# A change to a kernel

A Trainium2 kernel in raw Bass. Each change is traced through the code before it is run; then its result is given, and at the end why.

## The inputs

From the reference program:

~~~python
D_MODEL = 1024
BATCH = 1
SEQ = 256
DEPTH = 2
GRID_W = 64
NA_HEADS = 8
NA_HEAD_DIM = 64
NA_WIDTH = NA_HEADS * NA_HEAD_DIM
NA_WIN_R = 8
NA_WIN_C = 16
DA_HEADS = 4
DA_HEAD_DIM = 64
DA_V_DIM = 2 * DA_HEAD_DIM
DA_WIDTH = DA_HEADS * DA_V_DIM
MIX_WIDTH = NA_WIDTH + DA_WIDTH
IN_COLS = 4 * NA_WIDTH + 4 * DA_WIDTH
Q_BLOCK = 128
T5_BUCKETS = 32
T5_MAX_EXACT = 8
T5_MAX_DIST = 128
NORM_EPS = 1e-6
SUBLN_EPS = 1e-5
N_A_LAYERS = DEPTH // 2
N_B_LAYERS = DEPTH - N_A_LAYERS
POOL_WINDOWS = (2, 4, 8, 16)
N_POOL_GROUPS = len(POOL_WINDOWS)
POOL_GROUP = D_MODEL // N_POOL_GROUPS
HEAD_DIM = 128
N_HEADS = D_MODEL // HEAD_DIM
MOBA_BLOCK = 256
MOBA_TOPK = 3
Q_CHUNK = 64
D_FF = ((8 * D_MODEL // 3 + 255) // 256) * 256
ROPE_THETA = 10000.0
EPS = 1e-6
N_SUBLAYERS = 3
N_MOD = 3 * N_SUBLAYERS
MACARON_WEIGHT = 0.5
_drawn_inputs = setup_inputs
def setup_inputs(seed=0):
    out = dict(first_inputs(seed))
    for name, value in second_inputs(seed + 1).items():
        if name != "x":
            out[name + "_2"] = value
    return out
def setup_inputs(seed=0):
    import zlib
    import numpy as np
    out = dict(_drawn_inputs(seed))
    spreads = {}
    factors = {'norm_g': 5.13,
     'na_rpb': 4.675,
     'subln_g': 8.0,
     'final_g': 4.998,
     'kv_norm_2': 5.571,
     'k_norm_2': 8.0,
     'q_norm_2': 8.0}
    for name, (base, spread) in spreads.items():
        noise = np.random.default_rng([zlib.crc32(name.encode()), seed]).standard_normal(out[name].shape)
        drawn = base * np.exp(spread * noise) if base else spread * noise
        out[name] = __import__('jax').numpy.asarray(drawn.astype(out[name].dtype))
    for name, factor in factors.items():
        out[name] = (out[name] * factor).astype(out[name].dtype)
    return out
~~~

## The kernel

This version passes the check below. Parts that the changes do not touch are left out, as marked.

~~~python
import math
from contextlib import ExitStack
import numpy as np
import concourse.bass as bass
from concourse import mybir
ALU = mybir.AluOpType
ACT = mybir.ActivationFunctionType
AX = mybir.AxisListType
F32 = mybir.dt.float32
F32R = mybir.dt.float32r
P = 128
D = 1024
T = 256
NT = T // P
KC = D // P
DEPTH = 2
HEADS_NA, DH_NA = 8, 64
HEADS_DA, DV_DA = 4, 128
# ... lines 19 to 22 left out
NH, DH = 8, 128
UNIT = 2048
LOW_PIECE = 512
RAW, RING = 6, 4
BIASES = 2
EPS, SUB_EPS = 1e-6, 1e-5
NEG = -1e30
N_VEC = 20
QUIET = (("pool", ("up", 0, 1)), ("kv", ("up", 1, 0)))
# ... lines 32 to 37 stand in the diff
POOL_UP_FIRST = {(0, 0): (1, 2), (0, 1): (1, 2)}
POOL_KV = (0, 3)
POOL_OUT = (0, 1)
POOL_Q = (0,)
POOL_O = (0, 1, 2)
POOL_DOWN = (1, 3, 5, 7)
JOB_BANKS = (4, 5, 6)
ADA_BANK = 7
W_IN_ORDER = (2048, 2560, 3072, 0, 512, 1024, 3584, 1536)
IN_GROUPS = (("q", "b"), ("k", "b"), ("v", "b"), ("q", "a"), ("k", "a"), ("v", "a"), ("g", "b"), ("g", "a"))
class Signals:
# ... lines 49 to 51 left out
    def sem(self, kind):
        if kind not in self.sems:
            self.sems[kind] = self.ctx.enter_context(self.nc.semaphore(kind))
        return self.sems[kind]
    def inc(self, kind, *key):
        self.count[kind] = self.count.get(kind, 0) + 1
        assert (kind, key) not in self.seen, (kind, key)
        self.seen[kind, key] = self.count[kind]
        return self.sem(kind), 1
    def same(self, kind, key, other, other_key):
        self.seen[kind, key] = (other, self.seen[other, other_key])
    def at(self, kind, *key):
        assert not self.known or (kind, key) in self.known, (kind, key)
        value = self.known.get((kind, key), 1)
        if isinstance(value, tuple):
            kind, value = value
        return self.sem(kind), value
# ... lines 69 to 76 left out
    units, first = [], {}
    def column_groups(name, w, groups):
        first[name] = len(units)
# ... lines 80 to 84 left out
        first[name] = len(units)
# ... lines 86 to 89 left out
        column_groups(("up", layer, i), ffn_in[layer, i],
                      [((g * GC, (g + 1) * GC), (DFF + g * GC, DFF + (g + 1) * GC)) for g in range(NG)])
        row_pairs(("down", layer, i), ffn_out[layer, i])
    for layer in range(DEPTH):
# ... lines 94 to 118 left out
def program(nc, known, x_in, w_in, w_out, ffn_in, ffn_out, pool_w, w_kv, w_q, w_o, ada_w, kv_ada_w,
            norm_cols, ada_b_cols, c_cols, na_bias, t5_bias, lam_rows, sub_cols, qk_rows,
            pool_cols, rope, causal, window_weights, identity, out):
    units, first = weight_units(w_in, w_out, ffn_in, ffn_out, pool_w, w_kv, w_q, w_o)
# ... lines 123 to 129 left out
    for layer in range(DEPTH):
# ... lines 131 to 146 left out
    for v, half in HALVES:
# ... lines 148 to 154 left out
        for a, b, wait in ((*QUIET[0], 3), (*QUIET[1], 1), (("up", 0, 0), ("up", 0, 0), 3)):
# ... lines 156 to 162 left out
        for layer in range(DEPTH):
# ... lines 164 to 169 left out
    with ExitStack() as ctx:
        S = Signals(ctx, nc, known.get("signals", {}))
        job_bank, acc_bank = Banks(known.get("jobs", {})), Banks(known.get("accs", {}))
# ... lines 173 to 181 left out
        hn = sb("hn", [P, NT, D])
        h_hi = sb("h_hi", [P, KC, T], F32R)
        h_lo = sb("h_lo", [P, KC, T], F32R)
        row = sb("row", [P, D])
# ... lines 186 to 189 left out
        ccol = sb("ccol", [P, 3, KC])
# ... lines 191 to 194 left out
        stat = sb("stat", [P, 64])
        minus_half = sb("minus_half", [P, 2 * NH])
# ... lines 197 to 201 left out
        qk_stage = hn[:, :, 0:512]
# ... lines 203 to 205 left out
        with ExitStack() as one:
            qT = {b: sb(f"q{b}T", [P, 4, T], where=one) for b in "ab"}
            kT = {b: sb(f"k{b}T", [P, 4, T], where=one) for b in "ab"}
            vv = {b: sb(f"v{b}", [P, NT, 512], where=one) for b in "ab"}
            gg = {b: sb(f"g{b}", [P, NT, 512], where=one) for b in "ab"}
# ... lines 211 to 224 left out
        with ExitStack() as three:
            x_hat01 = sb("x_hat01", [P, NT, D], where=three)
# ... lines 227 to 234 left out
        ps = ctx.enter_context(nc.psum_tensor("ps", [P, 8, 512], F32))
# ... lines 236 to 238 left out
        x_in_sem = [ctx.enter_context(nc.semaphore(f"x_loaded{t}")) for t in range(NT)]
        first_in = ctx.enter_context(nc.semaphore("first_constants_loaded"))
# ... lines 241 to 248 left out
        N_FIRST, N_CONST = 16 * len(first_consts), 16 * len(consts)
        def bank(b, n=1):
            return ps[:, b:b + n, :].rearrange("p b c -> p (b c)")
        def st(i, n=1):
            return stat[:, i:i + n]
        NORMS = {"a0": (0, None), "a1": (1, None), "f00": (3, (0, 1)), "pool": (4, (3, 4)),
                 "f01": (5, (6, 7)), "kv": (9, (9, 10)), "f10": (6, (11, 12)), "moba": (7, (14, 15)),
                 "f11": (8, (17, 18))}
        pool_units = set()
        for layer in range(DEPTH):
            pool_units |= {first["in", layer] + k for k in POOL_IN}
            pool_units |= {first["out", layer] + k for k in POOL_OUT}
# ... lines 261 to 267 stand in the diff
        assert not pool_units & shared_units
        Q_K_T = {6: 0, 8: 1, 17: 3, 20: 4}
        DA_SCORES, DA_DIFF, DA_PT, DA_OUT = (10, 13, 16, 19), (12, 15, 18, 21), (14, 17, 20, 23), (15, 18, 21, 24)
        NA_PAIRS = HEADS_NA // 2
        NA_SCORES, NA_PT, NA_OUT = (21, 23, 25, 27), (24, 26, 28, 30), (25, 27, 29, 31)
        GATE_AT = {"b": group_end(6), "a": group_end(7)}
        YT_AT = {29: 0, 31: 1}
        def short_work(layer, s):
            work = [("ada_reduce", half) for half in sum_step.get((layer, s - 1), [])]
# ... lines 277 to 303 left out
        def norm_cols_of(name):
            col, vecs = NORMS[name]
            if vecs is None:
                return gcols[:, col, :], None
            return mods[:, vecs[1], :], mods[:, vecs[0], :]
# ... lines 309 to 311 left out
        def _(sp):
            sp.dma_start(x[:, 0, :], x_in[0:P, :]).then_inc(x_in_sem[0], 16)
            for u in range(NU):
                if u >= RAW:
                    sp.wait_ge(*S.at("unit_used", u - RAW))
                parts = units[u]
                into = raw[:, u % RAW, :].rearrange("p (k n) -> p k n", k=parts[0].shape[1])
                at = 0
                for part in parts:
# ... lines 321 to 329 stand in the diff
                    if j >= ADA_RING:
                        sp.wait_ge(*S.at("ada_used", j - ADA_RING))
                    part, pair = divmod(j, HALF_SLOTS)
                    w, col = vec_src[part // 2]
# ... lines 334 to 337 left out
            for t in range(NT):
                sp.wait_ge(*S.at("x_ready", "end", t))
# ... lines 340 to 346 left out
        def _(pool):
            pool.memset(minus_half[:], -0.5).then_inc(*S.inc("minus_half_ready"))
            pool.wait_ge(*S.at("minus_half_ready"))
            def rsqrt(at, n, *key):
                pool.wait_ge(*S.at("mean_ready", *key))
                pool.tensor_tensor(st(at, n), st(at, n), minus_half[:, 0:n], ALU.pow).then_inc(
                    *S.inc("rsqrt_ready", *key))
# ... lines 354 to 370 left out
            def link(ins):
                n = S.count.get("pool_chain", 0)
                ins.then_inc(*S.inc("pool_chain", n))
                pool.wait_ge(S.sem("pool_chain"), n + 1)
            def rope_keys(g):
                pool.wait_ge(*S.at("kv_copied", g))
                pool.wait_ge(*S.at("trig_ready"))
                for t in range(NT):
                    src = qk[:, t, g * 512:(g + 1) * 512].rearrange("p (h d) -> p h d", d=DH)
# ... lines 380 to 394 left out
                    if t == 0:
                        pool.wait_ge(*S.at("rsqrt_ready", "k", g))
                    pool.tensor_tensor(dst, dst, st(48 + 8 * g + 4 * t, 4).unsqueeze(2).broadcast_to([P, 4, DH]),
                                       ALU.mult).then_inc(*S.inc("roped", "k", g, t))
            def low_parts(name, upto=None):
                u0 = first[name]
                n = {"in": 16, "up": 2 * NG, "down": NG, "k": 8, "q": 4, "o": 4}[name[0]]
                for u in range(u0, u0 + n if upto is None else u0 + upto + 1):
                    low(u)
            def norm(name, last=None):
                for t in range(NT):
                    rsqrt(t, 1, name, t)
                    if t == 0:
# ... lines 408 to 414 stand in the diff
                    if column_fill(s):
                        low_parts(("in", layer), column_fill(s))
            low(first["up", 0, 0])
            for t in range(NT):
                rsqrt(t, 1, "fin", t)
                rsqrt(2 + t, 1, "f00", t)
                if t == 0:
                    low(first["up", 0, 0] + 1)
                    low(first["up", 0, 0] + 2)
# ... lines 424 to 461 left out
        def _(act):
            done = [0]
            def fill(upto):
                while done[0] <= min(upto, NU - 1):
                    u = done[0]
                    act.wait_ge(raw_in[u % RAW], raw_value(u))
                    if u >= RING:
                        act.wait_ge(*S.at("unit_used", u - RING))
                    act.activation(w_hi[:, u % RING, :], raw[:, u % RAW, :], ACT.Copy).then_inc(
                        *S.inc("w_hi_ready", u))
                    done[0] += 1
            def norm_stat(name, t, squares=hn):
                act.wait_ge(*S.at("x_ready", name, t))
                act.activation(squares[:, t, :], x[:, t, :], ACT.Square, accum_out=st(t)).then_inc(
                    *S.inc("squares_ready", name, t))
            def norm_scale(name, t, into=hn):
                act.wait_ge(*S.at("rsqrt_ready", name, t))
                act.wait_ge(*S.at("squares_ready", name, t))
                act.activation(into[:, t, :], x[:, t, :], ACT.Copy, scale=st(t)).then_inc(
                    *S.inc("x_hat_ready", name, t))
            def high_part(name, t, half, kind="xT_done"):
                act.wait_ge(*S.at(*((kind,) if name == "o" else ("h_staged",)), name, t, half))
                b = job_bank[kind, name, t, half]
                hi, _ = half_of(name, half)
                act.activation(hi[:, :, t * P:(t + 1) * P], bank(b).rearrange("p (k c) -> p k c", k=4),
                               ACT.Copy).then_inc(*S.inc("h_hi_ready", name, t, half))
            def stage_second(name, t, scale, shift, part, kind="xT_done"):
                b = job_bank[kind, name, t, 1]
                if part == 0:
                    act.wait_ge(*S.at(kind, name, t, 1))
                for k in (2 * part, 2 * part + 1):
                    kk = 4 + k
                    block_ = bank(b)[:, k * P:(k + 1) * P]
                    ins = act.activation(block_, block_, ACT.Identity, scale=scale[:, kk:kk + 1],
                                         bias=shift[:, kk:kk + 1] if shift is not None else 0.0)
                if part == 1:
                    ins.then_inc(*S.inc("staged_second", name, t))
                    S.same("h_staged", (name, t, 1), "staged_second", (name, t))
            def high_halves(name, t, scale, shift, between=None):
                stage_second(name, t, scale, shift, 0)
                high_part(name, t, 0)
                if between:
                    fill(between)
                stage_second(name, t, scale, shift, 1)
                high_part(name, t, 1)
            def norm_front(name, t):
                return lambda: norm_stat(name, t), lambda: norm_scale(name, t)
            def norm(name, last, front=norm_front):
                scale, shift = norm_cols_of(name)
                for part in front(name, 0):
                    part()
                fill(last + 1)
                if name == "a0":
                    act.wait_ge(first_in, N_FIRST)
                if name == "kv":
                    fill(last + 2)
                if shift is not None:
                    act.wait_ge(*S.at("mod_ready", NORMS[name][1][1]))
                high_halves(name, 0, scale, shift, last + 2 if name == "f11" else None)
                fill(last + 3)
                stat, scaled = front(name, 1)
                stat()
                fill(last + 4)
                scaled()
                high_halves(name, 1, scale, shift)
            def copy_pT(into, b, width, *key):
                act.wait_ge(*S.at("pT_done", *key))
                act.activation(into, bank(b)[:, 0:width], ACT.Copy).then_inc(*S.inc("pT_ready", *key))
            def row_copy(name, into=row):
                for half in range(2):
                    b = job_bank["row", name, half]
                    act.wait_ge(*S.at("row_done", name, half))
                    act.activation(into[:, half * 512:half * 512 + 512], bank(b), ACT.Copy).then_inc(
                        *S.inc("row_ready", name, half))
            def exps(s, w, rs, *key):
                for t in range(NT):
                    ins = act.activation(pr1[:, w, t, :], lg1[:, s, t, :], ACT.Exp, bias=st(rs + 2 + t), scale=-1.0,
                                         accum_out=st(rs + t))
                ins.then_inc(*S.inc("exp_ready", *key))
            def load_bias(i):
                if i >= len(heads_one):
                    return
                layer, kind, h = heads_one[i]
                act.dma_start(bias1[:, i % BIASES], na_bias[layer, h] if kind == "na" else t5_bias[h]).then_inc(
                    bias_in[i % BIASES], 16)
# ... lines 547 to 553 stand in the diff
                        key = ("da", layer, i)
                        copy_pT(pT1[:, i % 2].rearrange("p k q -> p (k q)"), job_bank[("pT", *key)], 512, *key)
                    elif what == "na_pT":
                        for h in (2 * i, 2 * i + 1):
                            key = ("na", layer, h)
                            copy_pT(pT1[:, h % 2].rearrange("p k q -> p (k q)"), job_bank[("pT", *key)], 512, *key)
                    elif what == "da_out":
# ... lines 561 to 566 left out
                        for t in range(NT):
                            ins = act.activation(row[:, t * P:(t + 1) * P], bank(b)[:, t * P:(t + 1) * P], ACT.Square,
                                                 scale=st(52 + NT * i + t), accum_out=st(44 + NT * i + t))
# ... lines 570 to 578 left out
                            exps(h % 2, h % 4, na_stat(h), "na", layer, h)
                    elif what == "da_scores":
                        for m in range(2):
                            act.wait_ge(*S.at("row_max_ready", "da", layer, i, m))
# ... lines 583 to 591 stand in the diff
                    act.wait_ge(*S.at("lambda_dots"))
                    act.activation(lamt[:, :, 2:4], lamt[:, :, 0:2], ACT.Exp).then_inc(*S.inc("lambda_exp"))
                    load_bias(0)
                    load_bias(1)
                for s in range(32):
                    for g in range(8):
                        if s == group_end(g):
# ... lines 599 to 614 stand in the diff
                o = first["out", layer]
                fill(o + 3)
                for t in range(NT):
                    high_part(("y", layer), t, 0, "yT_done")
            fill(first["up", 0, 0])
# ... lines 620 to 622 left out
            def final_front(name, t):
                def stat():
                    final_stat(name, t)
                def scaled():
# ... lines 627 to 629 left out
                    act.activation(hn[:, t, :], hn[:, t, :], ACT.Copy, scale=st(2 + t)).then_inc(
# ... lines 631 to 634 left out
            def final_stat(name, t):
                act.wait_ge(*S.at("x_ready", "fin", t))
                if t:
                    act.wait_ge(*S.at("squares_ready", "f00", 0))
                act.activation(squares_of_x, x[:, t, :], ACT.Square, accum_out=st(t)).then_inc(
                    *S.inc("squares_ready", "fin", t))
                act.wait_ge(*S.at("xg_ready", t))
                act.activation(squares_of_xg, hn[:, t, :], ACT.Square, accum_out=st(2 + t)).then_inc(
                    *S.inc("squares_ready", name, t))
            def copy_kT(s):
                if s in K_T:
                    g = K_T[s]
                    for pair in range(2):
# ... lines 648 to 650 left out
                        act.activation(kvT[:, h0:h0 + 2, :].rearrange("p h c -> p (h c)"), bank(b), ACT.Copy).then_inc(
                            *S.inc("kT_ready", g, pair))
            def ffn(layer, i):
                name = ("up", layer, i)
                u0 = first[name]
                def high_act(g):
                    act.wait_ge(*S.at("actT_done", name, g))
                    b = job_bank["actT", name, g]
                    act.activation(a_hi[:, 2 * g:2 * g + 2, :].rearrange("p k c -> p (k c)"), bank(b),
                                   ACT.Copy).then_inc(*S.inc("a_hi_ready", name, g))
                for s in range(4 * NG):
                    for g in range(NG):
                        if s == group_end(g):
# ... lines 664 to 667 left out
                            act.activation(ffn_tanh, ps[:, b:b + 2, 0:GC], ACT.Tanh, scale=0.5).then_inc(
# ... lines 669 to 684 left out
            def pooled_high_half(t, half):
                b = job_bank["mix", t, half]
                act.wait_ge(*S.at("mix_done", t, half))
                act.activation(h_hi[:, 4 * half:4 * half + 4, t * P:(t + 1) * P],
                               bank(b).rearrange("p (k c) -> p k c", k=4), ACT.Copy).then_inc(
# ... lines 690 to 701 left out
            scale, shift = norm_cols_of("f01")
# ... lines 703 to 705 left out
            act.wait_ge(*S.at("mod_ready", NORMS["f01"][1][1]))
# ... lines 707 to 712 left out
            u0 = first["kv"]
            norm("kv", u0 - 1)
            scale, shift = norm_cols_of("f10")
            for s in range(16):
# ... lines 717 to 722 left out
                for g in [g for g in range(4) if group_end(g) == s]:
                    act.wait_ge(*S.at("acc_done", "kv", g, 1))
                    b = acc_bank["kv", g]
                    into = (qk if g < 2 else kvv)[:, :, (g % 2) * 512:(g % 2) * 512 + 512]
                    act.activation(into, ps[:, b:b + 2, :], ACT.Copy).then_inc(*S.inc("kv_copied", g))
                    if g < 2:
                        act.wait_ge(*S.at("kv_copied", g))
                        for t in range(NT):
                            for h in range(4):
                                hh = slice(g * 512 + h * P, g * 512 + (h + 1) * P)
                                ins = act.activation(rot[:, t, hh], qk[:, t, hh], ACT.Square,
                                                     accum_out=st(48 + 8 * g + 4 * t + h))
# ... lines 735 to 743 left out
            scale, shift = norm_cols_of("moba")
            def q_square(t, c):
                act.wait_ge(*S.at("acc_done", "q", c, t))
                act.activation(hn[:, t, c * 512:c * 512 + 512], bank(acc_bank["q", c] + t), ACT.Square).then_inc(
                    *S.inc("q_squared", t, c))
            def copy_q2T(t, c):
                b = job_bank["q2T", t, c]
                act.wait_ge(*S.at("q2T_done", t, c))
                act.activation(q2T[:, 4 * c:4 * c + 4, t * P:(t + 1) * P], bank(b).rearrange("p (h c) -> p h c", h=4),
                               ACT.Copy).then_inc(*S.inc("q2T_ready", t, c))
# ... lines 754 to 809 left out
        def _(dve):
            done, low_done, sums_done = [0], [0], [0]
            def link(ins):
                n = S.count.get("dve_chain", 0)
                ins.then_inc(*S.inc("dve_chain", n))
                dve.wait_ge(S.sem("dve_chain"), n + 1)
            def reduce_vector(v, half):
                dve.wait_ge(*S.at("ada_sumT_done", v, half))
                b = job_bank["ada", v, half]
                dve.tensor_reduce(mods[:, v, 4 * half:4 * half + 4], bank(b).rearrange("p (k c) -> p k c", k=4),
                                  AX.X, ALU.add).then_inc(*S.inc("ada_reduced", v, half))
# ... lines 821 to 842 left out
            def ada(j):
# ... lines 844 to 846 left out
                for i in range(2):
                    k = 2 * pair + i
                    src, c = ada_raw[:, j % ADA_RING, i, :], ccol[:, 2, k:k + 1]
# ... lines 850 to 852 left out
                    into = acc
                    if k == KC - 1:
                        into = ada_acc[:, part % 2, :]
# ... lines 856 to 862 left out
            def lows(upto):
                while low_done[0] <= min(upto, NU - 1):
                    u = low_done[0]
                    if u in shared_units:
                        low_second(u)
                    elif u not in pool_units:
                        dve.wait_ge(*S.at("w_hi_ready", u))
                        dve.tensor_tensor(w_lo[:, u % RAW, :], raw[:, u % RAW, :], w_hi[:, u % RING, :].bitcast(F32),
                                          ALU.subtract).then_inc(*S.inc("w_lo_dve", u))
                        S.same("w_lo_ready", (u,), "w_lo_dve", (u,))
                    low_done[0] += 1
            def low_second(u):
                if u in shared_units:
                    dve.wait_ge(*S.at("w_hi_ready", u))
                    piece = slice(UNIT // 2, UNIT)
                    dve.tensor_tensor(w_lo[:, u % RAW, piece], raw[:, u % RAW, piece],
                                      w_hi[:, u % RING, piece].bitcast(F32), ALU.subtract).then_inc(
# ... lines 880 to 891 left out
            def fill(upto):
                while done[0] <= min(upto, NU - 1):
                    u = done[0]
                    lows(u)
                    sums(u)
                    done[0] += 1
            def norm_mean(name, t):
                dve.wait_ge(*S.at("squares_ready", name, t))
                dve.tensor_scalar(st(t), st(t), 1.0 / D, EPS, ALU.mult, ALU.add).then_inc(
                    *S.inc("mean_ready", name, t))
            def stage_first(name, t, scale, shift, kind="xT_done"):
                b = job_bank[kind, name, t, 0]
                dve.wait_ge(*S.at(kind, name, t, 0))
                both = bank(b).rearrange("p (k c) -> p k c", k=4)
                def wide(cols):
                    return cols[:, 0:4].unsqueeze(2).broadcast_to([P, 4, P])
                ins = dve.tensor_tensor(both, both, wide(scale), ALU.mult)
                if shift is not None:
                    link(ins)
                    ins = dve.tensor_tensor(both, both, wide(shift), ALU.add)
                ins.then_inc(*S.inc("staged_first", name, t))
                S.same("h_staged", (name, t, 0), "staged_first", (name, t))
            def low_part(name, t, half, kind="xT_done"):
                dve.wait_ge(*S.at("h_hi_ready", name, t, half))
                b = job_bank[kind, name, t, half]
                hi, lo = half_of(name, half)
                tok = slice(t * P, (t + 1) * P)
                dve.tensor_tensor(lo[:, :, tok], bank(b).rearrange("p (k c) -> p k c", k=4),
                                  hi[:, :, tok].bitcast(F32), ALU.subtract).then_inc(
                    *S.inc("h_lo_ready", name, t, half))
            def norm(name, last, update, begun=False):
                scale, shift = norm_cols_of(name)
                vecs = NORMS[name][1]
                assert vecs is None or vec_end[max(vecs)] <= last, (name, vec_end[max(vecs)], last)
                for t in range(NT):
                    if t or not begun:
                        update(t)
                    if t and name != "f00":
                        lows(last + 2)
                    if name != "f00" and (t or not begun):
                        norm_mean(name, t)
                    if t:
                        lows(last + 4)
                    stage_first(name, t, scale, shift)
# ... lines 936 to 942 stand in the diff
                    dve.wait_ge(*S.at("acc_done", src, t))
                    b = acc_bank[src, t]
                    if gate:
                        for half in range(2):
                            dve.wait_ge(*S.at("row_ready", gate, half))
                        link(dve.tensor_tensor(bank(b, 2), bank(b, 2), gate_row[:], ALU.mult))
# ... lines 949 to 958 stand in the diff
                b = job_bank[("scores", *key)]
                dve.wait_ge(*S.at("scores_done", *key))
                for t in range(NT):
                    ins = dve.tensor_tensor_reduce(lg1[:, s, t, :], bank(b)[:, t * T:(t + 1) * T],
                                                   bias1[:, i % BIASES, t, :], -1.0, 3.0e38, ALU.add, ALU.min,
                                                   st(rs + 2 + t))
# ... lines 965 to 988 left out
            def rotary_factors():
                for t in range(NT):
                    dve.wait_ge(*S.at("x_ready", "f01", t))
                for w in range(2):
                    for i, (trig_i, half) in enumerate(((0, 0), (1, 1), (0, 1), (1, 0))):
                        g = qk_norm[:, w, half * 64:half * 64 + 64].unsqueeze(1).broadcast_to([P, NT, 64])
                        ins = dve.tensor_tensor(trig_w[:, w, :, i, :], trig[:, :, trig_i, :], g, ALU.mult)
                ins.then_inc(*S.inc("trig_ready"))
                dve.wait_ge(*S.at("trig_ready"))
            def gate_na(layer):
# ... lines 999 to 1008 stand in the diff
                        y = hn[:, t, 512 + h * P:512 + (h + 1) * P]
                        ins = dve.scalar_tensor_tensor(out=y, in0=y, scalar=st(44 + NT * h + t),
                                                       in1=gg["b"][:, t, h * P:(h + 1) * P], op0=ALU.mult,
                                                       op1=ALU.mult)
                    ins.then_inc(*S.inc("y_gated_da", layer, t))
            def encoder_work(layer, s):
                for what, h in short_work(layer, s):
                    if what == "ada_reduce":
                        reduce_vector(*h)
                    elif what == "qkT":
                        q_or_k, kind = IN_GROUPS[h]
                        into = (qT if q_or_k == "q" else kT)[kind]
# ... lines 1021 to 1026 left out
                    elif what == "na_scores":
                        for head in (2 * h, 2 * h + 1):
# ... lines 1029 to 1032 left out
                            else:
                                dve.wait_ge(*S.at("exp_ready", "da", layer, HEADS_DA - 1, head))
# ... lines 1035 to 1044 left out
                    elif what == "diff":
# ... lines 1046 to 1056 left out
                        dve.reciprocal(st(52 + NT * h, NT), st(r0, NT)).then_inc(*S.inc("diff_ready", layer, h))
                    elif what == "na_out":
# ... lines 1059 to 1062 left out
                        b = job_bank["out", "na", layer, h]
                        pair = hn[:, :, h * 2 * DH_NA:(h + 1) * 2 * DH_NA].rearrange("p t (j d) -> p t j d", j=2)
                        dve.tensor_tensor(pair, bank(b)[:, 0:NT * P].rearrange("p (t j d) -> p t j d", t=NT, j=2),
                                          r.unsqueeze(3).broadcast_to([P, NT, 2, DH_NA]), ALU.mult).then_inc(
                            *S.inc("y_ready", "na", layer, h))
                    elif what == "sub_mean":
                        dve.wait_ge(*S.at("sub_squares", layer, HEADS_DA - 1))
                        dve.tensor_scalar(st(44, NT * HEADS_DA), st(44, NT * HEADS_DA), 1.0 / DV_DA, SUB_EPS,
# ... lines 1071 to 1083 stand in the diff
                            dve.wait_ge(*S.at("gate_tanh", layer, kind))
                            b = acc_bank["in", layer, (s - 3) // 4]
                            ga = gg[kind]
                            dve.scalar_tensor_tensor(out=ga[:], in0=ga[:], scalar=1.0, in1=ps[:, b:b + 2, :],
                                                     op0=ALU.add, op1=ALU.mult).then_inc(
# ... lines 1089 to 1101 left out
            def final_update(t):
# ... lines 1103 to 1105 left out
                dve.wait_ge(*S.at("x_ready", "fin", t))
                dve.tensor_tensor(hn[:, t, :], x[:, t, :], row[:], ALU.mult).then_inc(*S.inc("xg_ready", t))
                norm_mean("fin", t)
                dve.wait_ge(*S.at("squares_ready", "f00", t))
                dve.wait_ge(*S.at("rsqrt_ready", "fin", t))
                link(dve.tensor_scalar(st(2 + t), st(2 + t), st(t), st(t), ALU.mult, ALU.mult))
                dve.tensor_scalar(st(2 + t), st(2 + t), 1.0 / D, EPS, ALU.mult, ALU.add).then_inc(
                    *S.inc("mean_ready", "f00", t))
                dve.tensor_scalar(x[:, t, :], hn[:, t, :], st(t), None, ALU.mult).then_inc(*S.inc("x_ready", "f00", t))
                dve.wait_ge(*S.at("x_ready", "f00", t))
                dve.wait_ge(*S.at("rsqrt_ready", "f00", t))
                dve.tensor_scalar(st(2 + t), st(2 + t), st(t), None, ALU.mult).then_inc(
                    *S.inc("final_scale_ready", t))
            def ffn(layer, i):
                name = ("up", layer, i)
                u0 = first[name]
                def low_act(g):
# ... lines 1123 to 1125 left out
                    dve.tensor_tensor(a_lo[sl].rearrange("p k c -> p (k c)"), bank(b),
                                      a_hi[sl].rearrange("p k c -> p (k c)").bitcast(F32),
                                      ALU.subtract).then_inc(*S.inc("a_lo_ready", name, g))
                def gate(g):
# ... lines 1130 to 1135 left out
                    dve.tensor_tensor(ffn_act[:, g % 2], ps[:, b:b + 2, GC:2 * GC], ffn_gate, ALU.mult).then_inc(
# ... lines 1137 to 1165 left out
            def gate01(t):
                dve.wait_ge(*S.at("acc_done", ("pool",), t))
                both = bank(acc_bank[("pool",), t], 2)
                for half in range(2):
                    dve.wait_ge(*S.at("row_ready", "pool", half))
                dve.tensor_tensor(both, both, pool_gate, ALU.mult).then_inc(*S.inc("gated01", t))
            def add01(t):
                dve.wait_ge(*S.at("gated01", t))
                dve.tensor_tensor(x[:, t, :], bank(acc_bank[("pool",), t], 2), x[:, t, :], ALU.add).then_inc(
                    *S.inc("x_ready", "f01", t))
            def modulate_half(t, half):
                dve.wait_ge(*S.at("rsqrt_ready", "pool", t))
# ... lines 1178 to 1183 left out
                dve.tensor_tensor(hn[:, t, c], hn[:, t, c], pool_rows[:, 1, c], ALU.add).then_inc(
# ... lines 1185 to 1188 left out
            def pooled_low_half(t, half):
                ch, tok = slice(4 * half, 4 * half + 4), slice(t * P, (t + 1) * P)
                b = job_bank["mix", t, half]
                dve.wait_ge(*S.at("pooled_hi_ready", t, half))
                dve.tensor_tensor(h_lo[:, ch, tok], bank(b).rearrange("p (k c) -> p k c", k=4),
                                  h_hi[:, ch, tok].bitcast(F32), ALU.subtract).then_inc(
                    *S.inc("pooled_lo_ready", t, half))
            scale, shift = norm_cols_of("f01")
# ... lines 1197 to 1222 left out
            def rope_views(t, c):
                src = bank(acc_bank["q", c] + t).rearrange("p (h d) -> p h d", d=DH)
# ... lines 1225 to 1234 left out
            def rope_rest(t, c):
# ... lines 1236 to 1241 left out
                dve.tensor_tensor(o2, x2, c1, ALU.add).then_inc(*S.inc("roped", "q", t, c))
# ... lines 1243 to 1247 left out
            def query_mean(t, c):
                at = 48 + 8 * t + 4 * c
                dve.wait_ge(*S.at("q_squared", t, c))
                dve.tensor_reduce(st(at, 4), hn[:, t, c * 512:c * 512 + 512].rearrange("p (h d) -> p h d", d=DH),
                                  AX.X, ALU.add).then_inc(*S.inc("head_squares", "q", t, c))
# ... lines 1253 to 1257 left out
            u0 = first["kv"]
# ... lines 1259 to 1274 left out
            scale, shift = norm_cols_of("moba")
            assert vec_end[15] <= q - 1
            def q_factor(t, c):
                at = 48 + 8 * t + 4 * c
                dve.wait_ge(*S.at("rsqrt_ready", "q", t, c))
# ... lines 1280 to 1298 left out
            def mb_out(t, c):
# ... lines 1300 to 1304 left out
                dve.tensor_tensor(hn[:, t, c * 512:c * 512 + 512].rearrange("p (h d) -> p h d", h=4),
                                  bank(b).rearrange("p (h d) -> p h d", h=4),
                                  st(rs, 4).unsqueeze(2).broadcast_to([P, 4, DH]), ALU.mult).then_inc(
# ... lines 1308 to 1358 left out
        def _(pe):
# ... lines 1360 to 1375 left out
            def half_step(u, t, nk, k_in_lhs, lhs, banks, start, stop, done=None):
                hi, lo = lhs
                tok = slice(t * P, (t + 1) * P)
# ... lines 1379 to 1414 left out
            def column_product(name, groups, ready, freed, after):
                u0, b = first[name if name in first else name[0]], {}
# ... lines 1417 to 1426 left out
            def row_pair_half(name, n, i, t, lhs, b, k_in_lhs=None):
                u0 = first[name if name in first else name[0]]
# ... lines 1429 to 1446 left out
                            norm_T(next_norm, 0)
                    after(n_step)
            def h_ready(name):
                return lambda t, halves: [(k, name, t, half) for half in halves for k in ("h_hi_ready", "h_lo_ready")]
# ... lines 1451 to 1464 stand in the diff
                    pe.wait_ge(*S.at("modulated", t, half))
                    b = job("mix", (t, half), ("pooled_lo_ready", t, half))
                    for k in range(4):
                        kk = 4 * half + k
                        for i, (to, of) in enumerate(PAIRS):
                            if to == t:
                                ins = pe.matmul(bank(b)[:, k * P:(k + 1) * P], hn[:, of, kk * P:(kk + 1) * P],
# ... lines 1472 to 1482 left out
            def encoder_work(layer, s):
                for what, h in short_work(layer, s):
                    if what == "ada":
                        ada_sum(*h)
                    elif what == "qkT":
                        pe.wait_ge(*S.at("qk_staged", layer, h))
# ... lines 1489 to 1524 left out
                    elif what == "na_out":
                        pe.wait_ge(*S.at("v_ready", layer, "a"))
# ... lines 1527 to 1537 left out
                    elif what == "da_out":
                        key = ("da", layer, h)
                        pe.wait_ge(*S.at("v_ready", layer, "b"))
                        pe.wait_ge(*S.at("pT_ready", *key))
                        b = job("out", key, ("sub_squares", layer, h))
                        for t in range(NT):
                            for c in range(NT):
                                ins = pe.matmul(bank(b)[:, t * P:(t + 1) * P], pT1[:, h % 2, c, t * P:(t + 1) * P],
                                                vv["b"][:, c, h * DV_DA:(h + 1) * DV_DA], start=(c == 0),
                                                stop=(c == NT - 1))
# ... lines 1548 to 1558 stand in the diff
                    encoder_work(layer, s)
                def freed(g):
                    what, kind = IN_GROUPS[g]
                    return {"q": ("qk_staged", layer, g), "k": ("qk_staged", layer, g), "v": ("v_ready", layer, kind),
                            "g": ("gate_ready", layer, kind)}[what]
                column_product(("in", layer), 8, h_ready(name), freed, after)
                out_name = ("out", layer)
                after_name = "a1" if layer == 0 else "fin"
# ... lines 1567 to 1626 left out
            def pool_product(t, b, groups):
                tok = slice(t * P, (t + 1) * P)
# ... lines 1629 to 1764 left out
def kernel(**inputs):
    import concourse.bacc as bacc
    from concourse.bass_utils import run_bass_kernel_spmd
    def get(name):
        return np.ascontiguousarray(np.asarray(inputs[name]))
# ... lines 1770 to 1809 left out
    _, known = build({})
    nc, _ = build(known)
    result = run_bass_kernel_spmd(nc, [arrays], core_ids=[0])
    return np.asarray(result.results[0]["out"]).reshape(1, T, D)
~~~

## The check

Each version is built for the chip and then run in the instruction-level simulator with its race detector on. The run must end, and the outputs must be finite and agree with the reference within bounds. A version can fail by a data race, a semaphore race, a deadlock, NaN or inf, wrong values, a read of memory that it has not written, or a refusal by the build. The simulator fills memory that was never written with NaN and refuses most reads of bytes that still belong to an earlier tile. The race detector takes semaphore waits and drains, with what follows from them, as order. Queue order serves between TensorE's matmuls and transposes, except in the row-tile case below; on another engine it does not order a compute instruction's write after an earlier compute instruction's read, whatever the distance. It also counts as data races, when nothing orders them, two engines on one PSUM bank and 32-partition quadrant, reads included; two matmuls from different row tiles of one tiling mode into one bank and quadrant; and two Pool instructions in which different Q7 cores both read or both write the same 16 partitions, the cores being counted from each operand's start partition. A wait on an engine's compute instruction covers its earlier compute instructions. Most reads of SBUF or PSUM bytes last written under another tensor's name are refused, padding included.

## Change 1, to the kernel above

~~~diff
--- before.py
+++ after.py
@@ -32,6 +32,7 @@
 ADA_RING = 4
 ACT_T = {8: 0, 10: 1, **{4 * g + 2: g - 1 for g in range(3, NG)}}
 K_MEAN, K_T = {7: 0, 12: 1}, {19: 0, 20: 1}
+WARM_UP = (4, 4)
 SUM_STEPS = (5, 7, 9, 11, 12, 14, 15, 18, 22, 29)
 POOL_IN = (0, 5, 7, 9, 10, 11, 12, 13, 14, 15)
 POOL_UP = (0, *range(5, 2 * NG, 2))
@@ -261,7 +262,7 @@
             for i in range(2):
                 pool_units |= {first["up", layer, i] + k for k in (*POOL_UP, *POOL_UP_FIRST.get((layer, i), ()))}
                 pool_units |= {first["down", layer, i] + k for k in POOL_DOWN}
-        pool_units -= {first["up", 1, 0]}
+        pool_units -= {first["up", 1, 0], first["in", 0]}
         pool_units |= {first["kv"] + k for k in POOL_KV} | {first["q"] + k for k in POOL_Q} | {first["pool"]}
         pool_units |= {first["o"] + k for k in POOL_O}
         shared_units = {first["kv"] + 1, first["up", 1, 1] + 1, first["q"] + 1, first["q"] + 3}
@@ -321,9 +322,9 @@
                     n = part.shape[2]
                     sp.dma_start(into[:, :, at:at + n], part).then_inc(raw_in[u % RAW], 16)
                     at += n
-                if u == 0:
+                if u == 2:
                     sp.dma_start(x[:, 1, :], x_in[P:2 * P, :]).then_inc(x_in_sem[1], 16)
-                if u == 2:
+                if u == 3:
                     for to, src in consts:
                         sp.dma_start(to, src).then_inc(const_in, 16)
                 for j in ada_at(u - 1):
@@ -408,7 +409,10 @@
                         low(last + 1)
                         low_first(last + 2)
             for layer in range(DEPTH):
-                norm(f"a{layer}", first["in", layer] - 1)
+                if layer == 0:
+                    rsqrt(0, NT, "a0")
+                else:
+                    norm("a1", first["in", 1] - 1)
                 for s in range(32):
                     if s == DA_OUT[-1] + 1:
                         rsqrt(44, NT * HEADS_DA, "sub", layer)
@@ -547,7 +551,7 @@
             for into, src in first_consts:
                 act.dma_start(into, src).then_inc(first_in, 16)
             act.wait_ge(*S.at("minus_half_ready"))
-            act.activation(row[:, 0:1], minus_half[:, 0:1], ACT.Exp).then_inc(*S.inc("tables_loaded"))
+            act.activation(ccol[:, 1, 0:1], minus_half[:, 0:1], ACT.Exp).then_inc(*S.inc("tables_loaded"))
             def encoder_work(layer, s):
                 for what, i in short_work(layer, s):
                     if what == "da_pT":
@@ -583,9 +587,29 @@
                             if m:
                                 load_bias(heads_one.index((layer, "da", i)) + BIASES)
                             exps(m, 2 * (i % 2) + m, da_stat(i, m), "da", layer, i, m)
+            def first_norm():
+                scale, _ = norm_cols_of("a0")
+                fill(0)
+                act.wait_ge(first_in, N_FIRST)
+                stage_second("a0", 0, scale, None, 0)
+                stage_second("a0", 0, scale, None, 1)
+                high_part("a0", 0, 1)
+                fill(2)
+                act.wait_ge(*S.at("stat_filled"))
+                act.activation(hn[:, 0, :], x[:, 0, :], ACT.Square, accum_out=st(0)).then_inc(
+                    *S.inc("squares_ready", "a0", 0))
+                fill(3)
+                high_halves("a0", 1, scale, None)
+                act.wait_ge(x_in_sem[1], 16)
+                act.activation(hn[:, 1, :], x[:, 1, :], ACT.Square, accum_out=st(1)).then_inc(
+                    *S.inc("squares_ready", "a0", 1))
+                fill(4)
             for layer in range(DEPTH):
                 u0 = first["in", layer]
-                norm(f"a{layer}", u0 - 1)
+                if layer == 0:
+                    first_norm()
+                else:
+                    norm("a1", u0 - 1)
                 if layer == 0:
                     act.wait_ge(const_in, N_CONST)
                     act.activation(ccol[:, 1, :], ccol[:, 0, :], ACT.Tanh, scale=0.5).then_inc(*S.inc("c_tanh"))
@@ -599,16 +623,22 @@
                             what, kind = IN_GROUPS[g]
                             act.wait_ge(*S.at("acc_done", "in", layer, g, 1))
                             b = acc_bank["in", layer, g]
-                            both = ps[:, b:b + 2, :]
+                            if layer == 0:
+                                act.wait_ge(*S.at("half_root_ready"))
+                            def evacuate(into, fn=ACT.Copy, at=0, scale=1.0):
+                                if layer:
+                                    return act.activation(into, ps[:, b:b + 2, :], fn, scale=scale)
+                                for t in range(NT):
+                                    ins = act.activation(into[:, t, :], bank(b + t), fn, scale=st(at + t))
+                                return ins
                             if what in "qk":
                                 if g:
                                     act.wait_ge(*S.at("qkT_done", layer, {1: 0, 3: 1, 4: 3}[g], 1))
-                                act.activation(qk_stage, both, ACT.Copy).then_inc(*S.inc("qk_staged", layer, g))
+                                evacuate(qk_stage).then_inc(*S.inc("qk_staged", layer, g))
                             elif what == "v":
-                                act.activation(vv[kind][:], both, ACT.Copy).then_inc(*S.inc("v_ready", layer, kind))
+                                evacuate(vv[kind][:]).then_inc(*S.inc("v_ready", layer, kind))
                             else:
-                                act.activation(gg[kind][:], both, ACT.Tanh, scale=0.5).then_inc(
-                                    *S.inc("gate_tanh", layer, kind))
+                                evacuate(gg[kind][:], ACT.Tanh, 2, 0.5).then_inc(*S.inc("gate_tanh", layer, kind))
                     encoder_work(layer, s)
                     if column_fill(s):
                         fill(u0 + column_fill(s))
@@ -936,7 +966,7 @@
                     low_part(name, t, 0)
                     low_part(name, t, 1)
                 lows(last + 4)
-                if name in ("a0", "a1"):
+                if name == "a1":
                     fill(last + 3)
             def add_update(src, name, gate, gate_row=row):
                 def update(t):
@@ -949,10 +979,34 @@
                     dve.tensor_tensor(x[:, t, :], bank(b, 2), x[:, t, :], ALU.add).then_inc(
                         *S.inc("x_ready", name, t))
                 return update
-            def loaded(t):
-                dve.wait_ge(x_in_sem[t], 16)
-                dve.tensor_scalar(st(61), st(61), 1.0, None, ALU.mult).then_inc(*S.inc("x_ready", "a0", t))
-                dve.wait_ge(*S.at("x_ready", "a0", t))
+            def first_norm():
+                scale, _ = norm_cols_of("a0")
+                dve.wait_ge(*S.at("xT_done", "a0", 0, 0))
+                tok, b = slice(0, P), job_bank["xT_done", "a0", 0, 0]
+                both = bank(b).rearrange("p (k c) -> p k c", k=4)
+                dve.tensor_tensor(h_hi[:, 0:4, tok], both, scale[:, 0:4].unsqueeze(2).broadcast_to([P, 4, P]),
+                                  ALU.mult).then_inc(*S.inc("h_hi_first"))
+                S.same("h_hi_ready", ("a0", 0, 0), "h_hi_first", ())
+                dve.wait_ge(*S.at("h_hi_ready", "a0", 0, 0))
+                for k in range(4):
+                    ins = dve.scalar_tensor_tensor(out=h_lo[:, k, tok], in0=both[:, k, :], scalar=scale[:, k:k + 1],
+                                                   in1=h_hi[:, k, tok].bitcast(F32), op0=ALU.mult, op1=ALU.subtract)
+                ins.then_inc(*S.inc("h_lo_ready", "a0", 0, 0))
+                lows(0)
+                low_part("a0", 0, 1)
+                lows(2)
+                stage_first("a0", 1, scale, None)
+                low_part("a0", 1, 0)
+                low_part("a0", 1, 1)
+                lows(3)
+                for t in range(NT):
+                    dve.wait_ge(*S.at("squares_ready", "a0", t))
+                dve.tensor_scalar(st(0, NT), st(0, NT), 1.0 / D, EPS, ALU.mult, ALU.add).then_inc(
+                    *S.inc("mean_ready", "a0"))
+                lows(4)
+                dve.wait_ge(*S.at("rsqrt_ready", "a0"))
+                dve.tensor_scalar(st(2, NT), st(0, NT), 0.5, None, ALU.mult).then_inc(*S.inc("half_root_ready"))
+                fill(3)
             def bias_wait(i):
                 dve.wait_ge(bias_in[i % BIASES], 16 * (i // BIASES + 1))
             def logits(s, rs, i, *key):
@@ -999,10 +1053,20 @@
                 dve.wait_ge(*S.at("y_ready", "na", layer, NA_PAIRS - 1))
                 dve.wait_ge(*S.at("gate_ready", layer, "a"))
                 y = hn[:, :, 0:512]
-                dve.tensor_tensor(y, y, gg["a"][:], ALU.mult).then_inc(*S.inc("y_gated", layer, "a"))
+                if layer:
+                    dve.tensor_tensor(y, y, gg["a"][:], ALU.mult).then_inc(*S.inc("y_gated", layer, "a"))
+                    return
+                for t in range(NT):
+                    ins = dve.scalar_tensor_tensor(out=y[:, t, :], in0=y[:, t, :], scalar=st(t), in1=gg["a"][:, t, :],
+                                                   op0=ALU.mult, op1=ALU.mult)
+                ins.then_inc(*S.inc("y_gated", layer, "a"))
             def gate_da(layer):
                 dve.wait_ge(*S.at("rsqrt_ready", "sub", layer))
                 link(dve.tensor_tensor(st(44, NT * HEADS_DA), st(44, NT * HEADS_DA), st(52, NT * HEADS_DA), ALU.mult))
+                if layer == 0:
+                    by_token = st(44, NT * HEADS_DA).rearrange("p (h t) -> p h t", t=NT)
+                    link(dve.tensor_tensor(by_token, by_token, st(0, NT).unsqueeze(1).broadcast_to([P, HEADS_DA, NT]),
+                                           ALU.mult))
                 dve.wait_ge(*S.at("gate_ready", layer, "b"))
                 for t in range(NT):
                     for h in range(HEADS_DA):
@@ -1071,13 +1135,16 @@
                                           ALU.mult, ALU.add).then_inc(*S.inc("mean_ready", "sub", layer))
                     elif what == "yT":
                         low_part(("y", layer), h, 1, "yT_done")
-            link(dve.memset(stat[:], 1.0))
+            dve.memset(row[:, 0:512], 0.0).then_inc(*S.inc("row_zeroed"))
+            dve.memset(stat[:], 1.0).then_inc(*S.inc("stat_filled"))
             dve.wait_ge(first_in, N_FIRST)
             for layer in range(DEPTH):
                 u0 = first["in", layer]
-                norm(f"a{layer}", u0 - 1, loaded if layer == 0 else add_update(("out", 0), "a1", None))
                 if layer == 0:
+                    first_norm()
                     constants()
+                else:
+                    norm("a1", u0 - 1, add_update(("out", 0), "a1", None))
                 for s in range(32):
                     for kind in "ba":
                         if s == GATE_AT[kind]:
@@ -1451,14 +1518,16 @@
             def transpose_half(name, t, half, event, waits=()):
                 lhs_wait(waits)
                 b = job(event, (name, t, half), ("h_lo_ready", name, t, half))
-                src = x_hat01 if name == "f01" else hn
+                src = {"f01": x_hat01, "a0": x}.get(name, hn)
                 for k in range(4):
                     kk = 4 * half + k
                     ins = pe.transpose(bank(b)[:, k * P:(k + 1) * P], src[:, t, kk * P:(kk + 1) * P], ident[:])
                 ins.then_inc(*S.inc(event, name, t, half))
             def norm_T(name, t, hat=None):
+                if name == "a0":
+                    pe.wait_ge(x_in_sem[t], 16)
                 for half in range(2):
-                    transpose_half(name, t, half, "xT_done", [("x_hat_ready", hat or name, t)])
+                    transpose_half(name, t, half, "xT_done", [("x_hat_ready", hat or name, t)] if name != "a0" else ())
             def mix(t):
                 pe.wait_ge(late_in, 16)
                 for half in range(2):
@@ -1548,11 +1617,17 @@
                         ins.then_inc(*S.inc("out_done", *key))
                     elif what == "yT":
                         transpose_half(("y", layer), h, 1, "yT_done", [("y_gated_da", layer, h)])
+            def warm_up(n):
+                for i in range(n):
+                    pe.matmul(bank(ADA_BANK), row[:, 0:P], row[:, 0:512], start=True, stop=True)
+            pe.wait_ge(*S.at("row_zeroed"))
+            warm_up(WARM_UP[0])
             pe.wait_ge(first_in, N_FIRST)
             for layer in range(DEPTH):
                 name = f"a{layer}"
                 if layer == 0:
                     norm_T(name, 0)
+                    warm_up(WARM_UP[1])
                 def after(s):
                     if s == 2:
                         norm_T(name, 1)
~~~

### Trace

1. The hunks, in order.
 - `WARM_UP` gives two counts of dummy matmuls.
 - `pool_units` loses `first["in", 0]`, which is unit 0.
 - SP moves the load of `x[:, 1]` to u == 2 and the constants to u == 3.
 - Pool makes one `rsqrt(0, NT, "a0")`.
 - ACT's table-loading Exp writes `ccol[:, 1, 0:1]` in place of `row`.
 - ACT and DVE get `first_norm`, with raw x transposed, and `evacuate` scales by `st(0..3)`.
 - DVE fills to unit 3 before `constants()`.
 - `gate_na` and `gate_da` multiply by the root in layer 0.
 - `row` is zeroed, and `stat_filled` replaces a link.
 - PE transposes `x` for a0 and runs warm-up matmuls into bank 7.

2. Unit 0. Does anybody still make `w_lo` 0? `lows` handles any unit outside `pool_units` and `shared_units`, so DVE does it in `lows(0)` after `w_hi_ready` 0. Units 1 to 4 are absent from `POOL_IN` except 0, so DVE makes those too. Pool's first "in" unit is 5, and Pool can wait for `mean_ready` "a0" beforehand.

3. SP. RAW is 6, so u = 0..5 wait for nothing. `x[:, 1]` goes out after unit 2 and the constants after unit 3. PE waits `x_in_sem[1]` at 16 inside `norm_T("a0", 1)`, and ACT waits for the same value before its second Square. No SP wait stands in front of either load.

4. Access to `x[:, 0]` by ACT. The Square has no explicit `x_in_sem[0]` wait. ACT's `stage_second("a0", 0, ..., 0)` waits for `xT_done` (a0, 0, 1), which PE raises after its own `x_in_sem[0]` wait; the load is therefore ordered before the Square.

5. `row`. DVE zeroes `row[:, 0:512]` and increments; PE waits `row_zeroed`, then reads columns 0:128 and 0:512, all written. The old Exp into `row` would have raced with this memset; it now goes to `ccol[:, 1, 0:1]`. ACT's later Tanh overwrites that column. Between the two, ACT's fill of unit 4 waits `unit_used` 0, which PE can raise only after ACT's `w_hi_ready` 0, issued after the Exp, so completion is established. ACT's later Square into `row` comes at DA output, behind PE work.

6. Warm-up operands and bank. fp32 stationary [128,128] by moving [128,512] fills one 2 KiB bank, within the one-bank rule of the Trainium skill's PSUM page. Bank 7 is `ADA_BANK`. `start=True` on each leaves no accumulation to corrupt.

7. Banks of a0 jobs, three banks 4, 5, 6. The four halves are (0,0), (0,1), (1,0), (1,1); the fourth reuses the first's bank and waits for `h_lo_ready` (a0, 0, 0). DVE reads that bank first for `h_hi`, then four times in `scalar_tensor_tensor`, whose last instruction increments. Are the other three covered? A wait on an engine's compute instruction covers its earlier compute instructions, so they are. ACT does not touch this bank.

8. Half (0,0). `h_hi` is written by DVE, then `dve.wait_ge(*S.at("h_hi_ready", "a0", 0, 0))` precedes the reads of `h_hi`. `S.same` maps the key to `h_hi_first` with key `()`, the key used by its `inc`. Each DVE instruction has one PSUM tensor, with a pointer scalar from SBUF, so the one-PSUM-input rule is kept.

9. Half (0,1): ACT stages both parts, and `high_part` waits for `h_staged`, aliased to `staged_second`. DVE's `low_part` follows `h_hi_ready`. For t = 1, `stage_first` on DVE releases ACT's `high_part` of half 0; ACT's `stage_second` supplies half 1.

10. Is there a cycle? ACT fills 0..2 before waiting for anything from `norm_T("a0", 1)`, and DVE does `lows(2)` likewise. PE issues that transpose after step 2, which needs no unit beyond 2 if a step uses at most one new unit. Then unit 3 is filled, t = 1 is finished, and only then does `fill(4)` need `unit_used` 0. Unit 0's second use needs t = 1's halves and low parts up to 3, which DVE does before it waits for squares. The column order itself is left out.

11. Stats. The unlinked `memset(stat)` increments `stat_filled`; ACT waits for that before its first `accum_out`. DVE waits for `squares_ready` for t = 0 and 1, writes the mean, Pool raises to -0.5, DVE waits and writes `st(2, NT)` as half the root. ACT waits for `half_root_ready` before every layer 0 evacuation, which also covers `st(0)`. Whether `da_stat` or `na_stat` use columns 0 to 3 is in lines left out; printed fixed uses start at 44 for this phase.

12. Arithmetic. The token factor r commutes with the product, so q, k and v get r at evacuation. The gate takes tanh(0.5·r·g) with `st(2 + t)`, and `gg` becomes (1 + tanh)·g, without r. `gate_na` supplies `st(t)`. `gate_da` folds r into columns 44..51, viewed as (h, t) with t innermost, which matches `st(44 + NT * h + t)`. Both in-place multiplies are linked. Layer 1 keeps the old factors 1.0 and 0.5.

13. hn and x reuse. ACT's Squares into `hn` precede `qk_stage`, and the `half_root_ready` wait orders them through `squares_ready`. DVE's later update of `x` follows `acc_done` and those squares.

14. Removed events. `x_ready`, `x_hat_ready` and per-token `rsqrt_ready` of a0 have no remaining printed waiter: `norm_T` skips the wait for a0, and the norm helpers are no longer called for it.

15. `fill(3)` before `constants()`. The old a0 norm ended at `fill(2)`. Could `sums(3)` now run an `ada(j)` that reads `ccol[:, 2]` before it is written? The `ada_at` table, `sums` and `constants` are left out, so this stays open. Nothing printed shows a slot at unit 3.

16. Weighing. No printed line gives a fault. The riskiest new access is the evacuation's read of `st(0..3)`, closed by `act.wait_ge(*S.at("half_root_ready"))`. The earlier fill of step 15 is the main residue. A pass is forecast.

Verdict before the run: it passes the check (chance of passing: 71 in 100).

### Result

The version passed the check.

## Why change 1 passed

A near version failed with a data race:

~~~text
RaceCondition: Single-core race (core 0)
WRITE(stat) without proper synchronization with prior op WRITE(stat) which is DVE instruction #2, but this WRITE is only synchronized with DVE instructions through #1.
Prior Instruction I-2843 : DVE Memset out=[dt.float32@stat_set:[[64, 128], [1, 64]]] mode=Const constant=1065353216  update:S[dve_chain]++1
Current Instruction I-1418 : ACT Activation out=[dt.float32@hn_set:[[2048, 128], [1, 1024]], dt.float32@stat_set:[[64, 128], [1, 1]]] in=[dt.float32@x_set:[[2048, 128], [1, 1024]], 0, 1, 0] func=ActivationFunctionType.Square  update:S[squares_ready]++1
~~~

From that version to this one:

~~~diff
--- before.py
+++ after.py
@@ -596,4 +596,5 @@
                 high_part("a0", 0, 1)
                 fill(2)
+                act.wait_ge(*S.at("stat_filled"))
                 act.activation(hn[:, 0, :], x[:, 0, :], ACT.Square, accum_out=st(0)).then_inc(
                     *S.inc("squares_ready", "a0", 0))
@@ -985,5 +986,6 @@
                 both = bank(b).rearrange("p (k c) -> p k c", k=4)
                 dve.tensor_tensor(h_hi[:, 0:4, tok], both, scale[:, 0:4].unsqueeze(2).broadcast_to([P, 4, P]),
-                                  ALU.mult).then_inc(*S.inc("h_hi_ready", "a0", 0, 0))
+                                  ALU.mult).then_inc(*S.inc("h_hi_first"))
+                S.same("h_hi_ready", ("a0", 0, 0), "h_hi_first", ())
                 dve.wait_ge(*S.at("h_hi_ready", "a0", 0, 0))
                 for k in range(4):
@@ -1135,5 +1137,5 @@
                         low_part(("y", layer), h, 1, "yT_done")
             dve.memset(row[:, 0:512], 0.0).then_inc(*S.inc("row_zeroed"))
-            link(dve.memset(stat[:], 1.0))
+            dve.memset(stat[:], 1.0).then_inc(*S.inc("stat_filled"))
             dve.wait_ge(first_in, N_FIRST)
             for layer in range(DEPTH):
~~~

The weakest place is ACT's first write into `stat`: the Square with `accum_out=st(0)`, which lands in columns that DVE's `dve.memset(stat[:], 1.0)` also fills. Before the change, `norm_stat` waited for `x_ready` "a0". `loaded` raised that event on DVE, after the memset. `first_norm` drops that event.

Ahead of the Square, its remaining waits reach DVE only through PE. `xT_done` comes after PE's `row_zeroed` wait, so it covers DVE's first instruction, the memset of `row`, and not the second. ACT stages half 1 itself, and `fill(2)` waits only for loads, so neither adds a DVE event.

The near version's message shows this: I-2843, the memset of `stat` that updates `dve_chain`, against I-1418, the Square that updates `squares_ready`, with ACT "only synchronized with DVE instructions through #1". `link` made only DVE wait on `dve_chain`.

In this version the memset increments `stat_filled`, and `act.wait_ge(*S.at("stat_filled"))` stands just before the Square. The rule, from the check and the message, is that two engines' writes to the same bytes need an order made by semaphores. The same pair of versions also moves DVE's increment from `h_hi_ready`, which ACT's `high_part` also raises, to `h_hi_first`. The message does not concern that edit, and its effect alone is not run.

On a chip. No chip run of this version is shown, and a pass in the simulator leaves that open.

The trace in hindsight. The forecast was right. Step 11 decided it: it pairs the memset's `stat_filled` with ACT's wait before the first `accum_out`. It does not say that the older `x_ready` order was lost, and step 16 ranks the evacuation's read of `st(0..3)` as riskier than this write. One clause is false: step 8 gives each DVE instruction a pointer scalar, but the `tensor_tensor` that writes `h_hi` takes its scale as a broadcast tensor operand; the step's conclusion of one PSUM input for each instruction does not depend on it. Step 3's "No SP wait stands in front of either load" rests on the left-out `ada_at`, because an `ada_used` wait can stand between units. Step 10 rests on an assumed column order, and step 7 on the left-out job rotation. The pass settles, for the simulator, the doubts about `da_stat` and `na_stat` columns in step 11 and about `fill(3)` before `constants()` in step 15.

To carry over. When a change drops an engine's wait on an event, check what earlier writes of the signalling engine that wait also covered, initial memsets included, and find the semaphore that now orders them before the waiter's first write to the same buffer.
